# A change to a kernel

A Trainium2 kernel in Tile. Each change is traced through the code before it is run; then its result is given, and at the end why.

## The inputs

From the reference program:

~~~python
D_MODEL = 1024
BATCH = 1
SEQ = 512
DEPTH = 1
DEC_BATCH = 1
DEC_SEQ = 64
PAST_LEN = 256
CHUNK = 64
ML_HEADS = 4
ML_DHEAD = D_MODEL // ML_HEADS
ML_WIDTH = ML_HEADS * ML_DHEAD
CONV_W = 4
ATT_HEADS = 16
ATT_DHEAD = D_MODEL // ATT_HEADS
ATT_WIDTH = ATT_HEADS * ATT_DHEAD
BAND_CHUNKS = 8
MAX_REL = 128
D_FF = ((8 * D_MODEL) // 3 + 127) // 128 * 128
ALPHA = (2.0 * DEPTH) ** 0.25
BETA = (8.0 * DEPTH) ** -0.25
LN_EPS = 1e-5
NEG_INF = -1e30
SEG_SIZES = (ML_WIDTH,) * 4 + (ML_HEADS,) * 2 + (ATT_WIDTH,) * 3 + (D_MODEL,) * 2
SPLIT_IDX = [int(s) for s in np.cumsum(SEG_SIZES)[:-1]]
IN_WIDTH = int(sum(SEG_SIZES))
kernel_name = 'hybrid_streaming_mlstm_bandattn_step'
~~~

The reference program's inputs, by name, type and shape:

~~~text
x_prompt: float32 [1, 512, 1024]
x_sample: float32 [1, 64, 1024]
state_ml_conv: float32 [1, 1, 3, 2048]
state_ml_C: float32 [1, 1, 4, 256, 256]
state_ml_n: float32 [1, 1, 4, 256]
state_ml_m: float32 [1, 1, 4]
cache_att_k: float32 [1, 1, 256, 16, 64]
cache_att_v: float32 [1, 1, 256, 16, 64]
w_in: float32 [1, 1024, 9224]
b_ml_i: float32 [1, 4]
b_ml_f: float32 [1, 4]
ml_conv_w: float32 [1, 4, 2048]
ml_conv_b: float32 [1, 2048]
ml_norm_g: float32 [1, 1024]
att_rel_bias: float32 [1, 16, 257]
w_ml_proj: float32 [1, 1024, 1024]
w_att_proj: float32 [1, 1024, 1024]
w_out: float32 [1, 1024, 1024]
ffn1_w_gu: float32 [1, 1024, 5632]
ffn1_w_down: float32 [1, 2816, 1024]
ffn2_w_gu: float32 [1, 1024, 5632]
ffn2_w_down: float32 [1, 2816, 1024]
ln1_g: float32 [1, 1024]
ln1_b: float32 [1, 1024]
ln2_g: float32 [1, 1024]
ln2_b: float32 [1, 1024]
ln3_g: float32 [1, 1024]
ln3_b: float32 [1, 1024]
~~~

## The kernel

This version passes the check below. Parts that the changes do not touch are left out, as marked.

~~~python
import heapq
from collections import deque
from contextlib import ExitStack, nullcontext
import concourse.bass as bass
import concourse.tile as tile
from concourse import mybir
from concourse.masks import make_identity
from concourse._compat import with_exitstack
F32 = mybir.dt.float32
F32R = mybir.dt.float32r
I32 = mybir.dt.int32
AF = mybir.ActivationFunctionType
ALU = mybir.AluOpType
PSUM = bass.MemoryType.PSUM
P = 128
NP_ = 512
NS = 64
T = NP_ + NS
D = 1024
KT = D // P
FF = 2816
FT = FF // P
# ... lines 23 to 26 left out
ALPHA = 2.0 ** 0.25
EPS = 1e-5
# ... lines 29 to 35 left out
class Order:
# ... lines 37 to 43 left out
    def later(self, dt, fn):
        self.seq += 1
        heapq.heappush(self.heap, (self.now + dt, self.seq, fn))
    def pop(self):
        t, _, fn = heapq.heappop(self.heap)
# ... lines 49 to 60 left out
    def force(self, cond):
        while not cond():
            if self.heap:
                self.pop()
            elif next(self.bg[0][1], self) is self:
                self.bg.popleft()
# ... lines 67 to 70 left out
def tile_layer(ctx: ExitStack, tc: tile.TileContext, ins, outs):
    nc = tc.nc
    PE, ACT, DVE, POOL, SP = nc.tensor, nc.scalar, nc.vector, nc.gpsimd, nc.sync
    ctx.enter_context(tc.manual_schedule(engines={mybir.EngineType.PE}))
    od = Order()
    HALVES, BLOCKS = list(HALVES_[0]), list(BLOCKS_[0])
    later = od.later
# ... lines 78 to 90 left out
    def nm(s):
        uid[0] += 1
        return f"{s}_{uid[0]}"
    def slot(dt, pool=None, tag="s", **kw):
        return (pool or slots).tile([P, T], dt, tag=tag, name=nm(tag), **kw)
    def away(s):
        return dram.tile([P, T], F32, name=nm(s))
    def bank(tag="aux"):
        return psum.tile([P, 512], F32, tag=tag, name=nm(tag))
    def f(ap):
        return ap.bitcast(F32)
# ... lines 102 to 104 left out
    def mm(out, lhsT, rhs, start, stop, **kw):
# ... lines 106 to 115 left out
    def act(out, in_, func=AF.Copy, **kw):
        return ACT.activation(out, in_, func, **kw)
    def tt(out, a, b, op, eng=None):
        return (eng or DVE).tensor_tensor(out, a, b, op=op)
    def stt(out, a, s, b, op0, op1):
        return DVE.scalar_tensor_tensor(out=out, in0=a, scalar=s, in1=b, op0=op0, op1=op1)
# ... lines 122 to 125 left out
        return ts(out, in_, 1.0, 0.0, ALU.mult, ALU.add, eng=POOL)
# ... lines 127 to 130 left out
    HOT = 300
# ... lines 132 to 137 left out
    PIECES = {("in", 48), ("in", 40), ("in", 32)} | {(f"dn{n}", j, 0) for n in (1, 2) for j in GATED}
# ... lines 139 to 146 left out
    L_MEAN, L_STATS, L_SUMS, L_SPREAD = 300, 1440, 1300, 2300
    L_JOINT = 3200
    plan = []
    wst = {"dma": 0, "conv": 0, "taken": 0, "used": 0, "stop": 0}
# ... lines 151 to 158 left out
    def stay(c, raw):
        n = plan[c][1].shape[1]
        pieces = []
        for a in range(0, n, 512):
# ... lines 163 to 166 left out
            pieces.append((hi, lo))
        parts[c] = kept[plan[c][0]] = tuple(Stays(t) for t in zip(*pieces))
    stay_room = []
    def add_lo(lo, hi, src):
        act(lo, f(hi), scale=-1.0)
        return POOL.dma_start(lo, src, accum_op=ALU.add)
    def early(pool, key, group):
        c = [k for k, _ in plan].index(key)
        raw = wpool.tile([P, 1024], F32, tag="wr", name=nm("wr"), bufs=2)
        SP.dma_start(raw, plan[c][1])
        hi, lo = parts[c] = tuple(pool.tile([P, 1024], F32R, tag=t, name=nm(t), bufs=len(group)) for t in ("eh", "el"))
# ... lines 178 to 183 stand in the diff
        lo = wpool.tile([P, 1024], F32R, tag="wl", name=nm("wl"), bufs=NWB)
        if what in ("a", "u"):
            ds[what] = raws.pop(c)
        r1 = ds["a"]
        def put(a, t, behind=None):
            n = t.shape[1]
            ds["hi"] = act(hi[:, a:a + n], t)
            with tc.issue_after(behind.ins) if behind is not None else nullcontext():
                tt(lo[:, a:a + n], t, f(hi[:, a:a + n]), ALU.subtract)
# ... lines 193 to 201 stand in the diff
            for g in ((0,), (1,)) if single else ((0, 1),):
                for i in g:
                    tt(q[i], (r1[:, 512:], r2[:, :512])[i], r2[:, 512:], ALU.add)
                for i in g:
                    put(512 * i, q[i])
        elif what == "t":
            q = ds.pop("q")[1]
            for i, r in enumerate(ds.pop("r")):
                tt(r, q, r1[:, 512 * (1 - i):512 * (2 - i)], ALU.add)
# ... lines 211 to 222 stand in the diff
    @hot(30)
    def pump(limit=2):
        while True:
            c = wst["conv"]
            if wst["dma"] < len(plan) and plan[wst["dma"]][0] in EARLY + EARLY1:
                wst["dma"] += 1
                continue
            if c < len(plan) and plan[c][0] in EARLY + EARLY1:
                if c not in parts:
                    return
                wst["conv"] += 1
                continue
            if wst["dma"] < min(len(plan), c + 2):
                i = wst["dma"]
                if plan[i][0][0][:2] == "ds" and plan[i][0][2] in "tb":
                    wst["dma"] += 1
                    continue
                raws[i] = wpool.tile([P, 1024], F32, tag="wr", name=nm("wr"), bufs=2)
                src = plan[i][1]
                wst["load"] = SP.dma_start(raws[i][:, :src.shape[1]], src)
                wst["dma"] += 1
                continue
# ... lines 245 to 251 stand in the diff
                wst["used"] += 1
                wst["conv"] += 1
                continue
            if c < wst["stop"] and plan[c][0][0][:2] != "ds" and c < wst["taken"] + limit and wst["used"] < NWB:
                raw = raws.pop(c)
                n = plan[c][1].shape[1]
                if plan[c][0] in STAY:
                    stay(c, raw)
                    wst["conv"] += 1
# ... lines 261 to 268 left out
                else:
                    lo = wpool.tile([P, 1024], F32R, tag="wl", name=nm("wl"), bufs=NWB)
                    step = n if plan[c][0] not in PIECES else 512
                    for a in range(0, n, step):
                        front = k0a[0] if plan[c][0] == ("in", 42) else wst["sq"] if plan[c][0] == ("in", 48) else None
                        with tc.issue_after(front.ins) if front is not None else nullcontext():
                            act(hi[:, a:a + step], raw[:, a:a + step])
                        if plan[c][0] in ADDED:
                            added[plan[c][0]] = add_lo(lo[:, :n], hi[:, :n], plan[c][1])
                            continue
                        before = ds["x3"] if gated else wst.pop("behind", None)
# ... lines 280 to 288 left out
    def take(key):
        c = wst["taken"]
        assert plan[c][0] == key, (plan[c][0], key)
        wst["taken"] += 1
        if wst["conv"] <= c:
            pump(1)
        assert c in parts
        later(300, pump)
        return c
# ... lines 298 to 301 left out
    NORMAL = (((0,), (0,)), ((0,), (1,)))
# ... lines 303 to 307 left out
    class Act:
# ... lines 309 to 311 left out
        def get(self, k, hf):
            if self.ready is not None:
                od.force(lambda: (k, hf) in self.ready)
            return self.p[k]
    def gemm(tiles, xs, cbs, passes=NORMAL, tags=None):
        ids = {}
        pss = {}
        last = {}
        for p, (tl, _) in enumerate(passes):
            for t in tl:
                last[t] = p
        for p, (tl, hl) in enumerate(passes):
            nch = len(tiles[tl[0]])
            for c in range(nch):
                for t in tl:
                    if (t, c) not in ids and tiles[t][c][0][3:] == (1,) and tiles[t][c][0][:3] in kept:
                        ids[t, c] = kept[tiles[t][c][0][:3]]
                    elif (t, c) not in ids:
                        ids[t, c] = take(tiles[t][c][0])
                k0, nk = tiles[tl[0]][c][1]
                for i in range(nk):
                    k = k0 + i
                    ww = slice(i * P, (i + 1) * P)
                    st, sp = c == i == 0, c == nch - 1 and i == nk - 1
                    for t in tl:
                        wh, wl = ids[t, c] if isinstance(ids[t, c], tuple) else parts[ids[t, c]]
                        for hf in hl:
                            if (t, hf) not in pss:
                                pss[t, hf] = bank(tags[t] if tags else "mm")
                            xh, xl = xs.get(k, hf)
                            o = pss[t, hf][:, :HALVES[hf][1]]
                            mm(o, wh[:, ww], hs(xh, hf), st, False)
                            mm(o, wh[:, ww], hs(xl, hf), False, sp and wl is None)
                            if wl is not None:
                                mm(o, wl[:, ww], hs(xh, hf), False, sp)
                            od.tick()
                for t in tl:
                    if last[t] == p and not isinstance(ids[t, c], tuple):
                        done(ids[t, c])
            for t in tl:
                for hf in hl:
                    cbs[t](hf, pss[t, hf][:, :HALVES[hf][1]])
    def joined(keys, xs, cbs):
        pss = {(t, hf): bank("mm" if t == 0 else "aux")[:, :HALVES[hf][1]] for t in range(2) for hf in range(2)}
        last = len(DC) - 1
        for c, ts_ in [(c, (0, 1)) for c in range(last)] + [(last, (0,)), (last, (1,))]:
            ids = {t: take(keys[t][c]) for t in ts_}
            k0, nk = DC[c]
            for i in range(nk):
                ww = slice(i * P, (i + 1) * P)
                st, sp = k0 + i == 0, c == last and i == nk - 1
                for t in ts_:
                    wh, wl = parts[ids[t]]
                    for hf in range(2):
                        xh, xl = xs.get(k0 + i, hf)
                        mm(pss[t, hf], wh[:, ww], hs(xh, hf), st, False)
                        mm(pss[t, hf], wh[:, ww], hs(xl, hf), False, False)
                        mm(pss[t, hf], wl[:, ww], hs(xh, hf), False, sp)
                        od.tick()
            for t in ts_:
                done(ids[t])
                if c == last:
                    for hf in range(2):
                        cbs[t](hf, pss[t, hf])
    def one(key):
        return [[(key, (0, KT))]]
    w_in = ins["w_in"]
# ... lines 379 to 384 stand in the diff
            for e in range(2):
                plan.append(((f"gu{n}", j, e), ins[f"w_gu{n}"][e * FT + j]))
        stops.append(len(plan))
        order = [(j, c) for c in range(3) for j in range(2)]
        for j in DS:
            order += [(j + 1, 0), (j + 1, 2)] * (j == DS[0]) + [(j, x) for x in "autb"] + [(j, 0), (j, 2)] * (j != DL)
        order += [(j, c) for j in range(LAST[n], KT) for c in (0, 2)]
        order += [(LAST[n], c, 1) for c in (0, 2)]
        for j, c, *again in order:
            if c in ("a", "u"):
                plan.append(((f"ds{n}", j, c), ins[f"w_dn{n}"][j + (c == "u")][:, KT * P:2 * KT * P]))
                continue
            if c in ("t", "b"):
                plan.append(((f"ds{n}", j, c), None))
                continue
            k0, nk = DC[c]
            plan.append(((f"dn{n}", j, c, *again), ins[f"w_dn{n}"][j][:, k0 * P:(k0 + nk) * P]))
        stops.append(len(plan))
    def plan_in(cols_):
        for c in cols_:
            plan.append((("in", c), w_in[c]))
    plan_ffn(1)
    plan_in((48, 40, 32))
    plan.append(("if", ins["w_if"]))
    plan_in((59,))
    stops.append(len(plan))
    for j in range(1, KT):
        plan_in((*((49,) if j == 1 else ()), 40 + j, 32 + j))
    plan_in((*range(64, 70), 58))
    for j in range(0, KT, 2):
        a, b = ins["w_ap"][j], ins["w_ap"][j + 1]
        plan += [(("dsap", j, x), w) for x, w in (("a", a), ("u", b), ("b", b[:, :512]), ("t", None))]
    for h in range(4):
# ... lines 418 to 424 stand in the diff
    X = Act([(slot(F32R), slot(F32R)) for _ in range(KT)])
    first = ExitStack()
    fpool = first.enter_context(tc.tile_pool(name="first", bufs=1, side="right", reuse_waits="tile"))
    w0 = fpool.tile([P, 3, 1024], F32, name="w0")
    xr = [slot(F32) for _ in range(KT)]
    for c in range(3):
        parts[c] = tuple(wpool.tile([P, 1024], F32R, tag=t, name=nm(t), bufs=NWB) for t in ("wh", "wl"))
    wst["dma"] = wst["conv"] = wst["used"] = 3
# ... lines 433 to 436 left out
    for k0 in range(0, KT, 2):
        ww = slice(k0 * P, (k0 + 2) * P)
# ... lines 439 to 450 left out
    one_ = const.tile([P, P], F32, name="one")
    POOL.memset(one_, 1.0)
# ... lines 453 to 464 left out
    for _ in range(WARM):
        PE.matmul(idle[:, 0:P], one_, one_, start=True, stop=True)
    def split_x(hf, k):
        hi, lo = X.p[k]
# ... lines 469 to 485 left out
        act(ones_r, one_, scale=1.0 / P)
# ... lines 487 to 490 left out
    class Norm:
        def __init__(self, xs, scale, eps, gi, final=None, keep=False, away=None):
# ... lines 493 to 495 left out
            lp = self.lp = self.stack.enter_context(tc.tile_pool(name=nm("ln"), bufs=1, reuse_waits="tile"))
# ... lines 497 to 503 left out
        def cb(self, j):
            return lambda hf, ps: self.collect(j, hf, ps)
        def half(self, j, hf):
            if j not in self.d:
                self.d[j] = slot(F32)
            return hs(self.d[j], hf)
        def fetch(self, j, eng):
            self.d[j] = slot(F32)
            eng.dma_start(self.d[j], self.away[j])
        def residual(self, j, hf):
            if (j, hf) in self.prepared:
                return
            dh = self.half(j, hf)
            if self.away is not None:
                stt(dh, dh, self.scale, hs(self.c0, hf), ALU.mult, ALU.subtract)
                self.prepared.add((j, hf))
                return
            xh, xl = self.xs.p[j]
            stt(dh, hs(f(xh), hf), self.scale, hs(self.c0, hf), ALU.mult, ALU.subtract)
            stt(dh, hs(f(xl), hf), self.scale, dh, ALU.mult, ALU.add)
            self.prepared.add((j, hf))
        def collect(self, j, hf, ps):
            dh = self.half(j, hf)
            if j == 0:
                if self.away is not None:
                    stt(dh, dh, self.scale, ps, ALU.mult, ALU.add)
                else:
                    xh, xl = self.xs.p[j]
# ... lines 532 to 538 stand in the diff
                    self.rows()
# ... lines 540 to 546 stand in the diff
            stt(d, d, self.scale, self.c0, ALU.mult, ALU.subtract)
            self.prepared |= {(j, 0), (j, 1)}
        @hot(HOT)
        def take(self, j, cc, ps, op, last=False):
            d = self.d[j][:, cc]
            self.taken = tt(d, d, ps, op)
            if last:
                s1, s2 = self.s1[:, cc], self.s2[:, cc]
                sq = self.lp.tile([P, 320], F32, tag="sq", name=nm("sq"), bufs=2)[:, :HT_]
                act(sq, d, AF.Square)
                tt(s1, s1, d, ALU.add)
                tt(s2, s2, sq, ALU.add)
        @hot(HOT)
# ... lines 560 to 566 stand in the diff
            act(hs(self.c0, hf), cp[:, :n])
# ... lines 568 to 576 stand in the diff
            s1, s2 = hs(self.s1, hf), hs(self.s2, hf)
            sq = self.lp.tile([P, 320], F32, tag="sq", name=nm("sq"), bufs=2)[:, :HALVES[hf][1]]
            act(sq, dh, AF.Square)
            if j == KT - 1 and hf and self.final is not None:
                self.turned(hf, dh, sq)
# ... lines 582 to 591 stand in the diff
                for n, s in enumerate(ss):
                    mm(st[:, c:c + 1], s[:, t0:t0 + P], onec, n == 0, n == len(ss) - 1)
        def stats(self, hf):
            lp = self.lp
            s1, s2 = hs(self.s1, hf), hs(self.s2, hf)
            n, nb = HALVES[hf][1], len(BLOCKS[hf])
            bc = bank()[:, :n]
            mm(bc, ones_d, s1, True, True)
            with tc.high_priority(offset=HOT):
                mq = lp.tile([P, 320], F32, tag="sq", name=nm("mq"), bufs=2)[:, :n]
                square = act(mq, bc, AF.Square)
                stt(s2, mq, -float(KT), s2, ALU.mult, ALU.add)
                if not hf and self.gi != 1:
                    wst["sq"] = square
                    stops.pop(0)
                    wst["stop"] = stops[0]
                    later(0, pump)
            def spreads():
                st = bank()
                self.sums(hf, st, 0, (s2,))
                with tc.high_priority(offset=HOT):
                    var = lp.tile([P, 3], F32, tag="var", name=nm("var"), bufs=2)[:, :nb]
                    ts(var, st[:, 0:nb], self.eps, None, ALU.add)
                    rs, power = rsqrt_cols(lp, var, nb, f"rs{hf}")
                    dg = lp.tile([P, 320], F32, tag="sq", name=nm("dg"), bufs=2)[:, :n]
                    tt(dg[:, 0:2 * P].rearrange("p (b c) -> p b c", c=P), ident.unsqueeze(1).to_broadcast([P, 2, P]),
                       rs[:, 0:2].unsqueeze(2).to_broadcast([P, 2, P]), ALU.mult)
                    if nb == 3:
                        ts(dg[:, 2 * P:], ident[:, 64:], rs[:, 2:3], None, ALU.mult)
                later(L_SPREAD + 200 * hf, lambda: self.spread(hf, dg))
            later(L_MEAN, lambda: self.centre(hf, bc))
            later(L_SUMS + 200 * hf, spreads)
# ... lines 624 to 635 left out
        def turned(self, hf, dh, sq):
            t0 = HALVES[hf][0]
            blocks = BLOCKS[hf]
# ... lines 639 to 650 left out
            with tc.high_priority(offset=HOT):
                m = self.lp.tile([P, 3], F32, tag="m2", name=nm("m"), bufs=2)
                act(m[:, :nb], st[:, 0:nb])
                rs, _ = self.rsqrt(hf, st)
            z = {}
            for q in range(2):
                for b in range(nb):
                    z[b, q] = slot(F32)[:, :512]
                    last = stt(z[b, q], pts[b, q], m[:, b:b + 1], self.gb[q], ALU.subtract, ALU.mult)
            with tc.issue_after(last.ins):
                for (b, q), t in z.items():
                    stt(t, t, rs[:, b:b + 1], self.gb[2 + q], ALU.mult, ALU.add)
                    SP.dma_start(outs["yt"][b, :, q * 512:(q + 1) * 512], t)
        def centre(self, hf, bc):
            mb = hs(self.c0, hf)
            act(mb, bc)
            for j in range(KT):
                dh = hs(self.d[j], hf)
                tt(dh, dh, mb, ALU.subtract)
        def spread(self, hf, dg):
            rb = bank()[:, :HALVES[hf][1]]
            mm(rb, one_, dg, True, True)
            for j in range(KT):
                later(860 * j, lambda j=j: self.apply(j, hf, rb))
        def apply(self, j, hf, rb):
            if (j, 1) not in self.prepared:
# ... lines 677 to 679 left out
            dh = hs(self.d[j], hf)
            g = ccol(C_LN + self.gi * 16 + j)
            b_ = ccol(C_LN + self.gi * 16 + 8 + j)
            stt(dh, dh, g, rb, ALU.mult, ALU.mult)
            if self.final is None:
                if self.out.p[j] is None:
                    self.out.p[j] = (slot(F32R), slot(F32R))
                hi, lo = self.out.p[j]
# ... lines 688 to 695 stand in the diff
                    act(hs(hi, hf), dh, AF.Identity, bias=b_)
                    stt(hs(lo, hf), dh, b_, hs(f(hi), hf), ALU.add, ALU.subtract)
                self.out.ready.add((j, hf))
            else:
                act(dh, dh, AF.Identity, bias=b_)
                SP.dma_start(self.final[:, j, t0:t0 + n], dh)
        def close(self):
            if self.final is None:
                od.force(lambda: len(self.out.ready) == 2 * KT)
            else:
                od.drain()
            self.stack.close()
    HT_ = T // 2
    class Combos:
# ... lines 710 to 712 left out
        def tile(self):
            self.n += 1
            return slot(F32R, self.pool, "tx", bufs=self.nx) if self.n <= self.nx else slot(F32R)
        @hot(70)
        def put(self, n, i, ka, kb, room, behind=None):
            t, hi, lo = self.sums[2 * i + n], room(), room()
            act(hi, t)
            if n and i < 3:
                add_lo(lo, hi, t)
# ... lines 722 to 727 left out
        def add(self, i):
            r1, r2 = self.raw[4 + i], self.raw[i]
            a, b = slice(0, HT_), slice(HT_, T)
            u, v = self.sums[2 * i], self.sums[2 * i + 1]
            tt(u[:, a], r1[:, a], r1[:, b], ALU.subtract)
            stt(v[:, a], u[:, a], -1.0, r2[:, b], ALU.mult, ALU.subtract)
            tt(u[:, b], r2[:, b], r1[:, b], ALU.subtract)
            return stt(v[:, b], v[:, a], -1.0, r2[:, a], ALU.mult, ALU.subtract)
        @hot(80)
        def make(self, middle):
            a, b = slice(0, HT_), slice(HT_, T)
            after = None
            for n, (ka, kb) in ((1, ("t2", "t4")), (0, ("t1", "t3"))):
                for i in range(4):
                    t, hi, lo = self.sums[2 * i + n], self.tile(), self.tile()
                    with tc.issue_after(after.ins) if after is not None else nullcontext():
                        last = ACT.activation(hi, t, AF.Copy)
                        if n or i < 2:
                            add_lo(lo, hi, t)
# ... lines 747 to 749 left out
                    d[ka], d[kb] = (hi[:, a], lo[:, a]), (hi[:, b], lo[:, b])
                if n:
                    with tc.issue_after(last.ins):
                        after = middle()
            self.rest()
        def rest(self):
            a, b = slice(0, HT_), slice(HT_, T)
            for i in range(4):
                (h1, l1), (h2, l2) = self.xs.p[4 + i], self.xs.p[i]
                self.b[i].update(b11=(h1[:, a], l1[:, a]), b21=(h2[:, a], l2[:, a]), b22=(h2[:, b], l2[:, b]))
# ... lines 760 to 766 stand in the diff
            for i in range(4):
                ww = slice(half * 512 + i * P, half * 512 + (i + 1) * P)
                xh, xl = blocks[i][xk]
                for w, x in ((wh, xh), (wh, xl), (wl, xh)):
# ... lines 771 to 777 stand in the diff
        product(Y, "a", 0, "b21", True, own)
        done(ids["a"])
        step(2)
        product(X, "t", 0, "t2", False, False)
        ds["x3"] = step(3)
        product(Z, "u", 1, "t1", True, False)
        step(4)
        product(X, "u", 0, "t3", False, False)
        done(ids["u"])
        step(5)
        product(Z, "t", 1, "b22", False, own)
        done(ids["t"])
        step(6)
        product(X, "b", 0, "t4", False, True)
        done(ids["b"])
        step(7)
    class Inner(Combos):
        def __init__(self, xs, raw):
            super().__init__(xs, raw, {})
        def tile(self):
            return slot(F32R)
        def part(self, i):
            a, b = slice(0, HT_), slice(HT_, T)
            self.sums[2 * i], self.sums[2 * i + 1] = slot(F32), slot(F32)
            self.add(i)
            d = self.b.setdefault(i, {})
            for n, (ka, kb) in ((1, ("t2", "t4")), (0, ("t1", "t3"))):
# ... lines 805 to 813 left out
    class Units:
# ... lines 815 to 884 left out
        def second(self, u):
            Y = bank(u["tag"])[:, :HT_]
# ... lines 887 to 890 left out
        def run(self, tail):
            cur = ahead = None
            for j in self.js + [None]:
# ... lines 894 to 918 left out
                Z = new["Z"] = bank("mm")[:, :HT_]
# ... lines 920 to 978 left out
    class Hidden(Act):
# ... lines 980 to 994 left out
        def get(self, k, hf):
            self.upto(k + 4)
            return self.p[k]
    def down_pair(n, j, hp, inner, ln):
        A, B = slice(0, HT_), slice(HT_, T)
        def plain(t, tile_banks):
            for c in (0, 2):
# ... lines 1002 to 1004 left out
                for i in range(nk):
                    ww = slice(i * P, (i + 1) * P)
                    for ps, cc, new in tile_banks:
                        xh, xl = hp.get(k0 + i, 0)
                        for w, x in ((wh, xh), (wh, xl), (wl, xh)):
                            mm(ps, w[:, ww], x[:, cc], new and k0 + i == 0 and w is wh and x is xh,
                               c == 2 and i == nk - 1 and w is wl, skip_group_check=True)
                    od.tick()
                done(id_)
        V, W = bank()[:, :HT_], bank()[:, :HT_]
        plain(j + 1, ((V, A, True), (W, B, True)))
        X, Y, Z = bank("mm")[:, :HT_], bank("aux")[:, :HT_], bank("mm")[:, :HT_]
        def step(n):
            if n in (1, 3):
                cc, own = ((A, V), (B, W))[n // 2]
                ln.take(j, cc, X, ALU.add)
                with tc.issue_after(ln.taken.ins):
                    ln.take(j + 1, cc, own, ALU.add)
                return ln.taken
            elif n in (4, 5, 7):
                ln.take(j + 1, A if n == 7 else B, Z if n == 4 else X, ALU.subtract, n != 4)
        seven(f"ds{n}", j, inner.b, X, Y, Z, step)
        plain(j, ((Y, A, False), (Z, B, False)))
        for ps, cc in ((Y, A), (Z, B)):
            ln.take(j, cc, ps, ALU.add, True)
    def seven_alone(n, j, inner, ln):
        A, B = slice(0, HT_), slice(HT_, T)
        X, Y, Z = bank("mm")[:, :HT_], bank("aux")[:, :HT_], bank("mm")[:, :HT_]
        def step(n):
            if n in (1, 3):
                ln.take(j, (A, B)[n // 2], X, ALU.add)
                return ln.taken
            elif n in (2, 6):
                ln.take(j, (A, B)[n // 4], Y if n == 2 else Z, ALU.add)
# ... lines 1039 to 1044 stand in the diff
        with tc.tile_pool(name=nm("hr"), bufs=FT, side="right", reuse_waits="tile") as hr, \
                tc.tile_pool(name=nm("h0"), bufs=2 * NH0, side="right", reuse_waits="tile") as h0, ExitStack() as wstack:
            lastact = []
            def gate_cb(j):
                def cb(hf, ps):
                    if j not in hh:
                        hh[j] = hr.tile([P, T], F32, tag="h", name=nm("h"), bufs=FT + 1)
                    lastact[:] = [ACT.activation(hs(hh[j], hf), ps, AF.Silu)]
                return cb
            def up_cb(j):
                def cb(hf, ps):
                    with tc.issue_after(wst["lo"].ins) if prev is None and j == 0 else nullcontext():
                        tt(hs(hh[j], hf), hs(hh[j], hf), ps, ALU.mult)
                return cb
            def key(j, e):
                return [((f"gu{n}", j, e), (0, KT))]
            combos = Combos(xs, raw, [hr.tile([P, T], F32, tag="h", name=nm("h"), bufs=FT + 1) for _ in range(8)])
            j0 = CL[n]
            un = GateUp(n, j0, hr, None, None, combos)
            def weights():
                un.wp = wstack.enter_context(tc.tile_pool(name=nm("sw"), bufs=1, side="right", reuse_waits="tile"))
                un.load(j0)
                un.load(j0 + 1)
            if prev is None:
                for i in range(4):
                    with tc.issue_after(wst["behind"].ins):
                        combos.last = wst["behind"] = combos.add(i)
                gemm([key(0, 0), key(0, 1), key(1, 0)], xs, [gate_cb(0), up_cb(0), gate_cb(1)], WAVE3,
# ... lines 1073 to 1085 left out
            with wstack, tc.tile_pool(name=nm("st"), bufs=1, side="right", reuse_waits="tile") as un.tp, \
                    tc.tile_pool(name=nm("sx"), bufs=1, side="right", reuse_waits="tile") as sx:
# ... lines 1088 to 1109 left out
                        combos.put(0, i, "t1", "t3", combos.tile, un.lo)
# ... lines 1111 to 1120 left out
            with tc.tile_pool(name=nm("h1"), bufs=n1, side="right", reuse_waits="tile") as h1, \
                    tc.tile_pool(name=nm("hc"), bufs=n2, side="right", reuse_waits="tile") as hc:
                hp_.pools[1:3] = (h1, "hb", n1), (hc, "hc", n2)
                hp_.upto(7)
                ln = Norm(xs, 2.0 * ALPHA, 4.0 * EPS, gi, final, keep=final is None,
                          away=[ins["xT"][:, k] for k in range(KT)] if prev is None else XD)
# ... lines 1127 to 1132 left out
                ds["room"] = hr.tile([P, T], F32, tag="h", name=nm("q"), bufs=FT + 1)[:, :512]
# ... lines 1134 to 1152 left out
    H = ln1.out
    gstack = ExitStack()
    gp = gstack.enter_context(tc.tile_pool(name="gate", bufs=1, side="right", reuse_waits="tile"))
# ... lines 1156 to 1160 left out
    tp = tstack.enter_context(tc.tile_pool(name="gtmp", bufs=1, side="right", reuse_waits="tile"))
# ... lines 1162 to 1164 left out
    li, fx, t2, t3 = (tp.tile([4, T], F32, name=s) for s in ("li", "fx", "t2", "t3"))
    t1 = rows[0:4, :]
# ... lines 1167 to 1196 left out
        yield act(t1, t1, AF.Exp, scale=-1.0)
# ... lines 1198 to 1240 left out
    opool = []
    astack = ExitStack()
    OT = []
    apool = [None]
    NK = T + NPAST
    def out_cb(t, key, j):
        def cb(hf, ps):
            with tc.issue_after(k0a[0].ins) if j == 1 and key == "v" else nullcontext():
                act(hs(t, hf), ps)
            if hf == 1:
                SP.dma_start(outs[key][:, j, :], t)
# ... lines 1252 to 1363 left out
    def att_core(j, st):
# ... lines 1365 to 1369 left out
        def softmax(sc, mx, w, then, dt=3000):
            act(sc[:, :w], sc[:, :w], AF.Exp, scale=-1.0, bias=mx[:, 0:1], accum_out=mx[:, 2:3])
            @hot(300)
            def scale():
# ... lines 1374 to 1461 left out
    stp = pstack.enter_context(tc.tile_pool(name="st", bufs=1, side="right", reuse_waits="tile"))
    e1 = pstack.enter_context(tc.tile_pool(name="early1", bufs=1, side="right", reuse_waits="tile"))
    cw = pstack.enter_context(tc.tile_pool(name="cw", bufs=1, side="right", reuse_waits="tile"))
# ... lines 1465 to 1511 left out
    with tc.tile_pool(name="cx", bufs=1, side="right", reuse_waits="tile") as cx:
# ... lines 1513 to 1515 left out
        def room():
            free[0] -= 1
            return slot(F32R) if free[0] >= 0 else combos.tile()
# ... lines 1519 to 1543 left out
    opool.append(ostack.enter_context(tc.tile_pool(name="op", bufs=8, reuse_waits="tile")))
    apool[0] = astack.enter_context(tc.tile_pool(name="att", bufs=1, reuse_waits="tile"))
# ... lines 1546 to 1566 left out
        with tc.high_priority(offset=120):
# ... lines 1568 to 1585 left out
    for j in range(KT):
# ... lines 1587 to 1592 left out
        if j == 3:
            od.drain()
# ... lines 1595 to 1597 left out
            dkp = dkstack.enter_context(tc.tile_pool(name="dk", bufs=1, side="right", reuse_waits="tile"))
            ospool = tc.tile_pool(name="os", bufs=32, reuse_waits="tile")
            osp = ostack.enter_context(ospool)
            gap = ostack.enter_context(tc.tile_pool(name="ga", bufs=4, reuse_waits="tile"))
            OS = Act()
            osq = []
            def os_split():
# ... lines 1605 to 1614 left out
                for i in range(4):
                    r1, r2 = OT[4 + i], OT[i]
# ... lines 1617 to 1647 left out
    def ap_pair(j):
        A, B = slice(0, HT_), slice(HT_, T)
        X, Y, Z = bank("mm")[:, :HT_], bank("aux")[:, :HT_], bank("mm")[:, :HT_]
        g1, g2 = sg[j], sg[j + 1]
        o1, o2 = slot(F32, opool[0], "o"), slot(F32, opool[0], "o")
        def step(n):
            if n in (1, 3, 4):
                with tc.high_priority(offset=100):
                    act(*{1: (o1[:, A], X), 3: (o1[:, B], X), 4: (o2[:, B], Z)}[n], scale=-1.0 if n == 4 else 1.0)
            elif n in (2, 5, 6):
                with tc.high_priority(offset=60):
                    o, ps = {2: (o1[:, A], Y), 5: (o2[:, B], X), 6: (o1[:, B], Z)}[n]
                    tt(o, o, ps, ALU.subtract if n == 5 else ALU.add)
                    if n == 5:
                        tt(g2[:, B], g2[:, B], o2[:, B], ALU.mult)
                    if n == 6:
                        tt(g1, g1, o1, ALU.mult)
                        SP.dma_start(MD[j], g1)
            else:
                with tc.high_priority(offset=60):
                    stt(g2[:, A], X, -1.0, g2[:, A], ALU.mult, ALU.mult)
                    SP.dma_start(MD[j + 1], g2)
# ... lines 1670 to 1675 left out
    od.drain()
# ... lines 1677 to 1679 left out
    sgp = gstack.enter_context(tc.tile_pool(name="sg0", bufs=4, side="right", reuse_waits="tile"))
    hstack = ExitStack()
    hp = hstack.enter_context(tc.tile_pool(name="hp", bufs=8, reuse_waits="tile"))
    HF = []
    mstack = ExitStack()
    mp = mstack.enter_context(tc.tile_pool(name="ml", bufs=1, reuse_waits="tile"))
# ... lines 1686 to 1689 left out
    hf_ = mp.tile([P, 5, 258], F32, name="hf")
# ... lines 1691 to 1702 left out
    def conv_start(ct):
        def cb(hf, ps):
            if hf == 0:
                DVE.tensor_copy(R[:, 515:518], cols[:, C_HIST + 3 * ct:C_HIST + 3 * ct + 3])
                with tc.high_priority(offset=120):
                    act(R[:, 3:259], ps)
            else:
                with tc.high_priority(offset=120):
                    act(R[:, 259:515], ps[:, :256])
                    act(R[:, 518:582], ps[:, 256:320])
                POOL.tensor_copy(conv_st[:, ct, 0:3], R[:, 512:515])
                POOL.tensor_copy(conv_st[:, ct, 3:6], R[:, 579:582])
        return cb
    def conv_rest(ct, scale, room, tail=None):
# ... lines 1717 to 1721 left out
        hi, lo = room(), room()
# ... lines 1723 to 1743 left out
    def load_c0(h):
        c0 = mp.tile([P, 516], F32, tag="c0", name=nm("c0"))
# ... lines 1746 to 1748 left out
    def ml_kq(h):
# ... lines 1750 to 1752 left out
        for e in range(2):
            ct = 8 + 2 * h + e
            cb = conv_start(ct)
# ... lines 1756 to 1791 left out
        for e in range(2):
            ct = 2 * h + e
            cb = conv_start(ct)
            gemm(one(("in", ct)), H, [cb])
            _, hi, lo = conv_rest(ct, 1.0, lambda: slot(F32R, mp, "qk", bufs=4), qtail[:, e, :])
# ... lines 1797 to 1799 left out
    def ml_decay(h, st):
# ... lines 1801 to 1803 left out
        with tc.high_priority(offset=120):
            act(wdb, mb[:, 0:66])
        st["wdb"] = wdb
        c0, c0v = st.pop("c0", None) or load_c0(h)
# ... lines 1808 to 1851 left out
    def ml_late(h, st):
        W, (c0, ch, cl), wdb, qs_ = st["W"], st["C"], st["wdb"], st["qs"]
# ... lines 1854 to 1915 left out
        def norm():
# ... lines 1917 to 1925 left out
            rs, _ = rsqrt_cols(mp, var, 5, "mrs")
# ... lines 1927 to 1960 left out
    mg = Act()
# ... lines 1962 to 1965 left out
    od.space = 380
# ... lines 1967 to 1973 left out
    od.space = 0
    od.drain()
    SP.dma_start(outs["conv"], conv_st)
    mstack.close()
    rstack = ExitStack()
    mgp = rstack.enter_context(tc.tile_pool(name="mg", bufs=16, side="right", reuse_waits="tile"))
    hts = ExitStack()
    htp = hts.enter_context(tc.tile_pool(name="ht", bufs=16, side="right", reuse_waits="tile"))
    gmp = hts.enter_context(tc.tile_pool(name="gm", bufs=4, reuse_waits="tile"))
    HT = Act()
    def ht_split():
        for o in HF:
            hi, lo = slot(F32R, htp, "H"), slot(F32R, htp, "H")
            act(hi, o)
            yield tt(lo, o, f(hi), ALU.subtract)
            HT.p.append((hi, lo))
        for c in raw:
            yield act(sg[c], sg[c], AF.Sigmoid)
            gated.append(c)
# ... lines 1993 to 1995 left out
    od.bg.append((1300, ht_split()))
    matt = [slot(F32) if j < 4 else slot(F32, gmp, "gm") for j in range(KT)]
    for m, d in zip(matt, MD):
        SP.dma_start(m, d)
    for j in range(4):
        sg[j] = slot(F32, sgp, "sg")
        SP.dma_start(sg[j], GD[j])
    gate(7, None, "s", AF.Sigmoid)
    od.force(lambda: len(HT.p) == KT)
    def mp_cb(j):
        def cb(hf, ps):
            od.force(lambda: j in gated)
            s, m = hs(sg[j], hf), hs(matt[j], hf)
            tt(s, s, ps, ALU.mult)
            tt(m, m, s, ALU.add, POOL)
            if len(mg.p) <= j:
                mg.p.append((slot(F32R, mgp, "mg"), slot(F32R, mgp, "mg")))
# ... lines 2013 to 2031 stand in the diff
    ln3 = ffn(ln2.out, 2, 2, ln2.d, outs["y"], ln2)
    ln3.close()
_OUTS = (("y", (P, KT, HALVES_[1][0][1])), ("yt", (2, P, D)), ("conv", (P, 16, 6)), ("pC", (4, P, 2, 258)), ("sC", (4, P, 2, 258)), ("m", (4, 2)),
         ("k", (P, KT, T)), ("v", (P, KT, T)))
def kernel(**inputs):
    import numpy as np
# ... lines 2038 to 2051 left out
    for i in range(3):
        cols[:, C_LN + 16 * i:C_LN + 16 * i + 8] = colvec(a[f"ln{i + 1}_g"][0])
        cols[:, C_LN + 16 * i + 8:C_LN + 16 * i + 16] = colvec(a[f"ln{i + 1}_b"][0])
# ... lines 2055 to 2064 left out
    c0 = np.zeros((4, P, 2, 258), np.float32)
    c0[..., :256] = a["state_ml_C"][0, 0].reshape(4, 2, P, 256).transpose(0, 2, 1, 3)
    c0[..., 256] = a["state_ml_n"][0, 0].reshape(4, 2, P).transpose(0, 2, 1)
# ... lines 2068 to 2080 left out
        "w_o": wtiles(a["w_out"][0]),
# ... lines 2082 to 2088 left out
    feed, ins = {}, {}
    for k, v in arrays.items():
        feed[f"in_{k}"] = v
        ins[k] = nc.dram_tensor(f"in_{k}", v.shape, mybir.dt.from_np(v.dtype), kind="ExternalInput").ap()
# ... lines 2093 to 2112 left out
~~~

## The check

Each version is built for the chip and then run in the instruction-level simulator with its race detector on. The run must end, and the outputs must be finite and agree with the reference within bounds. A version can fail by a data race, a semaphore race, a deadlock, NaN or inf, wrong values, a read of memory that it has not written, or a refusal by the build. The simulator fills memory that was never written with NaN and refuses most reads of bytes that still belong to an earlier tile. Tile gives a tile its slot at its first write; tiles of one tag take their slots in the order in which the code first writes them, while other ready work may be reordered; a deadlock over slots is found when the kernel is built.

## Change 1, to the kernel above

~~~diff
--- before.py
+++ after.py
@@ -178,6 +178,7 @@
         act(hi, raw)
         add_lo(lo, hi, plan[c][1])
     ds = {}
+    rooms = [None]
     def split_ds(c):
         what = plan[c][0][2]
         hi = wpool.tile([P, 1024], F32R, tag="wh", name=nm("wh"), bufs=NWB)
@@ -193,9 +194,11 @@
         if what == "a":
             put(0, r1)
         elif what == "u":
-            own = plan[c][0][0] == "dsap" and plan[c][0][1] > 0
-            room = lambda: (slot(F32, opool[0], "o") if own else slot(F32))[:, :512]
-            single = plan[c][0][0] != "dsap" and plan[c][0][1] > DS[0]
+            out = plan[c][0][0] == "dso"
+            own = plan[c][0][0] == "dsap" and plan[c][0][1] > 0 or out
+            room = lambda: rooms[0].tile([P, 512], F32, tag="rm", name=nm("rm")) if out else \
+                (slot(F32, opool[0], "o") if own else slot(F32))[:, :512]
+            single = plan[c][0][0] not in AUBT and plan[c][0][1] > DS[0]
             q = ds["q"] = [ds["room"]] * 2 if single else [room() for _ in range(2)]
             ds["r"] = [room() for _ in range(2)] if own else [q[1]] * 2
             r2 = ds["u"]
@@ -211,12 +214,12 @@
                 q = r
                 put(512 * i, r)
             ds["t", plan[c][0][1]] = ds["hi"]
-            if plan[c][0][0] == "dsap":
+            if plan[c][0][0] in AUBT:
                 del ds["a"]
         else:
             x1 = ds.pop("x1", None)
             put(0, ds.pop("u")[:, :512], x1)
-            if plan[c][0][0] != "dsap":
+            if plan[c][0][0] not in AUBT:
                 del ds["a"]
             ds["go"] = False
         parts[c] = (hi, lo)
@@ -245,7 +248,9 @@
             gated = c < len(plan) and plan[c][0][0][:2] == "dn" and plan[c][0][1] in GATED and plan[c][0][2:] == (0,)
             if gated and not ds.get("x3"):
                 return
-            if c < wst["stop"] and plan[c][0][0][:2] == "ds" and plan[c][0][2] == "b" and plan[c][0][0] != "dsap" and not ds.get("go"):
+            if c < wst["stop"] and plan[c][0][0][:2] == "ds" and plan[c][0][2] == "b" and plan[c][0][0] not in AUBT and not ds.get("go"):
+                return
+            if c < len(plan) and plan[c][0][0] == "dso" and rooms[0] is None:
                 return
             if c < wst["stop"] and plan[c][0][0][:2] == "ds" and c < wst["taken"] + 4 and wst["used"] < NWB:
                 split_ds(c)
@@ -379,6 +384,8 @@
     DC = ((0, 8), (8, 8), (16, 6))
     DS = (2, 4, 6)
     DL = 6
+    OP = (1, 3)
+    AUBT = ("dsap", "dso")
     stops = []
     def plan_ffn(n):
         for j in range(CL[n]):
@@ -418,7 +425,11 @@
         plan_in((8 + 2 * h, 9 + 2 * h, 2 * h, 2 * h + 1, *FILL[h]))
     plan_in((63,))
     plan += [(("mp", j), ins["w_mp"][j]) for j in range(KT)]
-    plan += [(("o", j), ins["w_o"][j]) for j in range(KT)]
+    plan.append((("o", 0), ins["w_o"][0]))
+    for j in OP:
+        a, b = ins["w_o"][j], ins["w_o"][j + 1]
+        plan += [(("dso", j, x), w) for x, w in (("a", a), ("u", b), ("b", b[:, :512]), ("t", None))]
+    plan += [(("o", j), ins["w_o"][j]) for j in (5, 6, 7)]
     plan_ffn(2)
     stops.append(len(plan))
     wst["stop"] = stops[0]
@@ -532,7 +543,7 @@
                     stt(dh, hs(f(xh), hf), self.scale, ps, ALU.mult, ALU.add)
                     stt(dh, hs(f(xl), hf), self.scale, dh, ALU.mult, ALU.add)
                 self.prepared.add((j, hf))
-                later(2800, lambda: self.shift(hf, dh))
+                later(1600 if self.gi == 1 else 2800, lambda: self.shift(hf, dh))
             else:
                 od.force(lambda: (j, hf) in self.prepared)
                 if j == KT - 1 and self.final is not None and hf == 0:
@@ -540,7 +551,7 @@
                 with tc.high_priority(offset=HOT):
                     tt(dh, ps, dh, ALU.add)
                     self.moments(j, hf, dh)
-                if j < KT - 1 and (self.away is None or j + 1 not in DS):
+                if j < KT - 1 and self.gi != 1 and (self.away is None or j + 1 not in DS):
                     self.residual(j + 1, hf)
         def whole(self, j):
             d = self.d[j]
@@ -560,7 +571,7 @@
         def shift(self, hf, dh):
             n = HALVES[hf][1]
             cp = bank()
-            dr = self.lp.tile([P, 320], F32R, tag="dr", name=nm("dr"))[:, :n] if self.away is None else \
+            dr = self.lp.tile([P, 320], F32R, tag="dr", name=nm("dr"))[:, :n] if self.gi == 1 else \
                 self.lp.tile([P, 320], F32R, tag="sq", name=nm("dr"), bufs=2)[:, :n]
             act(dr, dh)
             mm(cp[:, :n], ones_r, dr, True, True)
@@ -568,9 +579,16 @@
             tt(dh, dh, hs(self.c0, hf), ALU.subtract)
             act(hs(self.s1, hf), dh)
             act(hs(self.s2, hf), dh, AF.Square)
-            self.residual(1, hf)
+            if self.gi != 1:
+                self.residual(1, hf)
             self.shifted.add(hf)
-            if self.away is not None and hf == 1:
+            if self.gi == 1 and hf == 1:
+                d = self.d[OP[0]][:, HT_:]
+                stt(d, d, self.scale, self.c0[:, HT_:], ALU.mult, ALU.subtract)
+                self.prepared |= {(OP[0], 0), (OP[0], 1)}
+                for j in range(OP[0] + 1, KT):
+                    later(600 + 2000 * (j - 2), lambda j=j: self.whole(j))
+            elif self.away is not None and hf == 1:
                 for j in range(2, DL):
                     later(600 if j < 4 else 12000, lambda j=j: self.whole(j))
         def moments(self, j, hf, dh):
@@ -582,10 +600,10 @@
                 return
             tt(s1, s1, dh, ALU.add)
             last = tt(s2, s2, sq, ALU.add)
-            if j == KT - 1 and self.away is not None:
+            if j == KT - 1 and self.gi != 1:
                 wst["behind"] = last
             if j == KT - 1:
-                later(L_JOINT if hf and self.away is not None else L_STATS, lambda: self.stats(hf))
+                later(L_JOINT if hf and self.gi != 1 else L_STATS, lambda: self.stats(hf))
         def sums(self, hf, st, q, ss):
             for i, t0 in enumerate(BLOCKS[hf]):
                 c = 3 * q + i
@@ -688,8 +706,10 @@
                 if self.keep:
                     with tc.issue_after(self.rounded.ins) if self.rounded is not None else nullcontext():
                         act(dh, dh, AF.Identity, bias=b_)
-                    if self.away is None:
+                    if self.gi == 1:
                         SP.dma_start(XD[j][:, t0:t0 + n], dh)
+                    elif hf:
+                        POOL.dma_start(XD[j], self.d[j])
                     self.rounded = act(hs(hi, hf), dh)
                     tt(hs(lo, hf), dh, hs(f(hi), hf), ALU.subtract)
                 else:
@@ -760,7 +780,7 @@
     def seven(name, j, blocks, X, Y, Z, step, own=False):
         ids = {}
         def product(ps, what, half, xk, start, stop):
-            for w in "aubt" if name == "dsap" else "autb":
+            for w in "aubt" if name in AUBT else "autb":
                 if what not in ids and w not in ids:
                     ids[w] = take((name, j, w))
             wh, wl = parts[ids[what]]
@@ -771,7 +791,7 @@
                     mm(ps, w[:, ww], x, start and i == 0 and w is wh and x is xh, stop and i == 3 and w is wl,
                        skip_group_check=True)
                 od.tick()
-        own = own or name == "dsap"
+        own = own or name in AUBT
         product(X, "a", 1, "b11", True, False)
         ds["x1"] = step(1)
         ds["go"] = True
@@ -1039,6 +1059,26 @@
             elif n in (4, 5, 7):
                 ln.take(j + 1, A if n == 7 else B, Z if n == 4 else X, ALU.subtract)
         seven(f"ds{n}", j, inner.b, X, Y, Z, step, True)
+    def out_pair(j, blocks, ln):
+        A, B = slice(0, HT_), slice(HT_, T)
+        X, Y, Z = bank("mm")[:, :HT_], bank("aux")[:, :HT_], bank("mm")[:, :HT_]
+        def step(n):
+            if n == 1 and j == OP[0]:
+                d = ln.d[j][:, A]
+                with tc.high_priority(offset=HOT):
+                    stt(d, d, ln.scale, X, ALU.mult, ALU.add)
+            elif n in (1, 3):
+                ln.take(j, (A, B)[n // 2], X, ALU.add)
+            elif n in (2, 6):
+                if n == 2 and j == OP[0]:
+                    od.force(lambda: 1 in ln.shifted)
+                    d = ln.d[j][:, A]
+                    with tc.high_priority(offset=HOT):
+                        tt(d, d, ln.c0[:, A], ALU.subtract)
+                ln.take(j, (A, B)[n // 4], Y if n == 2 else Z, ALU.add, True)
+            else:
+                ln.take(j + 1, A if n == 7 else B, Z if n == 4 else X, ALU.subtract, n != 4)
+        seven("dso", j, blocks, X, Y, Z, step)
     XD = [away("xd") for _ in range(KT)]
     def ffn(xs, n, gi, raw, final=None, prev=None):
         hh = {}
@@ -2013,19 +2053,49 @@
             hi, lo = mg.p[j]
             act(hs(hi, hf), m)
             tt(hs(lo, hf), m, hs(f(hi), hf), ALU.subtract)
+            if hf and j > 3:
+                if j < KT - 1:
+                    later(600, lambda: combine(j - 4))
+                else:
+                    combine(3)
         return cb
+    MB = [{} for _ in range(4)]
+    def combine(i):
+        a, b = slice(0, HT_), slice(HT_, T)
+        r1, r2 = matt[4 + i], matt[i]
+        (h1, l1), (h2, l2) = mg.p[4 + i], mg.p[i]
+        d = MB[i]
+        d.update(b11=(h1[:, a], l1[:, a]), b21=(h2[:, a], l2[:, a]), b22=(h2[:, b], l2[:, b]))
+        tt(r1[:, a], r1[:, a], r1[:, b], ALU.subtract)
+        tt(r1[:, b], r2[:, b], r1[:, b], ALU.subtract)
+        stt(r2[:, b], r1[:, a], -1.0, r2[:, b], ALU.mult, ALU.subtract)
+        stt(r2[:, a], r2[:, b], -1.0, r2[:, a], ALU.mult, ALU.subtract)
+        for r, ka, kb in ((r2, "t4", "t2"), (r1, "t1", "t3")):
+            hi, lo = slot(F32R), slot(F32R)
+            act(hi, r)
+            if i < 3:
+                add_lo(lo, hi, r)
+            else:
+                tt(lo, r, f(hi), ALU.subtract)
+            d[ka], d[kb] = (hi[:, a], lo[:, a]), (hi[:, b], lo[:, b])
     for j in range(KT):
         gemm(one(("mp", j)), HT, [mp_cb(j)])
     hts.close()
     hstack.close()
     gate_close = gstack.close
-    ln2 = Norm(H, ALPHA, EPS, 1, keep=True)
+    rooms[0] = rstack.enter_context(tc.tile_pool(name="rm", bufs=4, side="right", reuse_waits="tile"))
+    ln2 = Norm(H, ALPHA, EPS, 1, keep=True, away=XD)
+    for j in range(3):
+        ln2.fetch(j, SP)
+    for j in range(3, KT):
+        later(4000 + 1000 * j, lambda j=j: ln2.fetch(j, SP))
     estack = ExitStack()
     epool = estack.enter_context(tc.tile_pool(name="early", bufs=1, reuse_waits="tile"))
     for i, key in enumerate(EARLY):
         later(4000 + 6800 * i, lambda key=key: early(epool, key, EARLY))
-    for j in range(5):
-        gemm(one(("o", j)), mg, [ln2.cb(j)])
+    gemm(one(("o", 0)), mg, [ln2.cb(0)])
+    for j in OP:
+        out_pair(j, MB, ln2)
     gemm([[(("o", j), (0, KT))] for j in (5, 6, 7)], mg, [ln2.cb(j) for j in (5, 6, 7)], SKEW3, ["mm", "mm", "aux"])
     rstack.close()
     gate_close()
~~~

### Trace

1. Inventory, in diff order.
- `rooms = [None]` holds a pool later. `split_ds` gives key "dso" four [P,512] F32 tiles of tag "rm". `del ds["a"]` now tests `AUBT`.
- `pump`: "b" of "dso" is not gated on `go`; "dso" returns while `rooms[0] is None`.
- Constants `OP=(1,3)` and `AUBT`. The plan becomes o0, dso1 a,u,b,t, dso3 a,u,b,t, o5, o6, o7.
- `Norm`: tests on `away` become tests on `gi`; shift delay is 1600 for gi 1; shift prepares d[1] B and schedules `whole` for 2..7; moments and stats are keyed on gi.
- `apply`: for gi 0 `POOL.dma_start(XD[j], self.d[j])` when hf is 1.
- `seven`: "aubt" order and `own` for `AUBT`. New `out_pair`. New `combine`, `MB`. The tail has the "rm" pool, `away=XD`, fetches, and two `out_pair` calls.

2. Does `combine` form the same combinations as `Combos.add`?
- There: u_a = r1a−r1b, v_a = −u_a−r2b, u_b = r2b−r1b, v_b = −v_a−r2a. In `make`, t2=v_a, t4=v_b, t1=u_a, t3=u_b.
- Here: r1[a] = r1a−r1b (t1). r1[b] = r2b−r1b, with r2b and r1b both still original (t3). r2[b] = −r1[a]−r2b = v_a (t2). r2[a] = −r2[b]−r2a = v_b (t4).
- The loop `(r2, "t4", "t2")` gives columns a to t4 and b to t2, and `(r1, "t1", "t3")` agrees. The swapped order is intended and right.

3. Does combining destroy `matt` before `mp_cb` has rounded it?
- `combine(i)` needs mg.p[i] and mg.p[4+i] with both halves. It is queued only at `hf and j > 3`, after the hi and lo writes of j. i=0,1,2 follow j=4,5,6; i=3 runs at once.
- matt[4..7] lie in `gmp`, closed by `hts.close()`. combine(2) is queued 600 after tile 6, and tile 7 has 16 ticks of three matmuls of hundreds of columns. The body of `tick` is left out, but the 6800 spacing of `early` against one weight tile points to about 400 per tick, so it pops before the close.

4. Weight side: do "a","u" of dso match "dsap"?
- Both use `a, b = w[j], w[j+1]`, "b" is `b[:, :512]`, and "t" has None. Loads skip "tb". X starts with "a" half 1 against b11, which is mg[4+i]; half 1 is k 4..7. These agree.
- `room()` is called four times per pair, two for q and two for r, equal to bufs=4. Pair 3 reuses the tiles after pair 1's "t" put, which depends on nothing in pair 3.
- `take` order: product 1 takes a; product 3 wants "t" and takes u, b, t in plan order. The a raw is kept until "t", and `del ds["a"]` follows there.
- The pool is set before `out_pair`, and take(("o",0)) precedes any dso, so the `rooms[0] is None` return cannot make `assert c in parts` fail.

5. XD: who writes it before `ln2.fetch`? ln1 has gi 0 and `keep=final is None`, so its `apply` stores the whole d[j] at hf 1.
- Was hf 0 applied by then? Stats for hf 0 start at 1440 after its collect; those for hf 1 start 3200 after a later collect, and spread adds 200 more. With equal 860·j offsets, hf 0 of each j comes first. The stored value follows `act(dh, dh, AF.Identity, bias=b_)`, so both halves are final.
- ln3 has keep False and stores nothing. ln2 overwrites XD half by half after the fetches were traced; Tile orders those accesses.
- ln2 scales it by ALPHA in `collect`, `shift`, `whole`, or the first step.

6. Is d[j] present when `whole(j)` pops? Take construction as time 0.
- o0's second half ends near 6500, shift(1) near 8100, whole(2) near 8700, whole(3) near 10700, whole(7) near 18700.
- Fetches 0..2 are immediate; fetch 3 pops at 7000 and fetch 7 at 11000. Even shift(1) at 6000 would put whole(3) at 8600. The heap pops by time, so `od.force` does not invert them.

7. Row j=1 by hand.
- step(1): d[1][A] = ALPHA·d + X. The shift of half 1 touches only `[:, HT_:]`, so A is not scaled twice in either order.
- step(2): `od.force(lambda: 1 in ln.shifted)`, A −= c0[A], then take Y with last=True. Half 0's shift was queued earlier, so c0, s1 and s2 cover all of A, which may straddle the halves.
- step(3) adds X to B, prepared in shift(1). step(6) adds Z and sums B. Every column is summed once.
- Row 2: steps 4 and 5 subtract on B with last at 5; step 7 handles A. whole(2) precedes step 4, which is twelve ticks or more past its product 1. Its banks, columns and signs are the same as in `seven_alone`.
- Row 3: whole(3) is long before out_pair(3), near 17000. Row 4 likewise.

8. Rows 5..7 go through `collect`, which forces `(j, hf) in self.prepared`; only `whole` supplies that now, and it is queued for 2..7. Row 0's moments come from shift. Stats for gi 1 keep L_STATS as before, since away None and gi 1 coincided earlier.

9. PSUM: Y holds an aux bank while step(2) may force shift(1), which needs another aux for cp. Is there a second? `joined` holds two aux banks at once, so yes. cp's matmul depends on d[0] only, not on Y's drain. No cycle.

10. Tag "wr" has bufs=2, and `early` allocates a third raw while two raws of dso are held. Its DMA waits for the release of one of these raws, which follows dso's splits. None of that needs the early tile. Could a fetch queued on SP behind it close a cycle? fetch 0..2 are traced earlier, and o0 with pair 1 needs no later fetch. For the second `early`, at 10800, fetches 3 to 6 precede it and the held raws are released by pair 3's splits. No cycle appears.

11. Slots: H is no longer read for the residual, which frees 16 tiles, and `MB` uses 16. With eight d tiles the demand resembles the old H plus d, while `out` comes after MB's last reads. "rm" adds 8 KiB after `ht`, `hp` and `gm` (28 tiles of 2304 bytes) close. The full total is left out and cannot be formed.

12. Operands: `add_lo(lo, hi, r)` has the form that `Combos.put` uses, with POOL issuing the accumulating DMA as the Trainium skill's DMA page requires. POOL touches no PSUM. The new DVE stt has one PSUM input.

13. Weighing: no fault was found. The riskiest access is row 1's half-prepared d, closed by the force on `ln.shifted`; next is the fetch before `whole`, closed by the delays. Remaining doubt lies in unseen slot counts and space. The forecast is a pass.

Verdict before the run: it passes the check (chance of passing: 77 in 100).

### Result

The version passed the check.

## Why change 1 passed

A near version read memory that it had not written, or went out of bounds:

~~~text
RuntimeError: Attempt to read data for sbuf tensor c0_2218_14103 (id: 1604) accessed memory that's potentially conflicting with
  - og_1684_10826 (line 95, id: 1251)
~~~

From that version to this one:

~~~diff
--- before.py
+++ after.py
@@ -1068,8 +1068,12 @@
                 with tc.high_priority(offset=HOT):
                     stt(d, d, ln.scale, X, ALU.mult, ALU.add)
-                    tt(d, d, ln.c0[:, A], ALU.subtract)
             elif n in (1, 3):
                 ln.take(j, (A, B)[n // 2], X, ALU.add)
             elif n in (2, 6):
+                if n == 2 and j == OP[0]:
+                    od.force(lambda: 1 in ln.shifted)
+                    d = ln.d[j][:, A]
+                    with tc.high_priority(offset=HOT):
+                        tt(d, d, ln.c0[:, A], ALU.subtract)
                 ln.take(j, (A, B)[n // 4], Y if n == 2 else Z, ALU.add, True)
             else:
~~~

The weakest place is row 1 of the first `out_pair`. `step(1)` runs four ticks after `gemm(one(("o", 0)), ...)` ends, but `c0` is first written by `act(hs(self.c0, hf), cp[:, :n])` in `shift`, queued `later(1600 ...)` after the half of row 0 that it serves.

The near version subtracted `ln.c0[:, A]` in `step(1)`. Nothing had forced the shift, so a read in the code's order came before the write. The message fits: `c0_2218_14103` was read while its bytes still belonged to `og_1684_10826`. It names no reader, and `load_c0` also makes tiles called `c0`. But the only lines that differ move the subtract of `ln.c0[:, A]` and put a force before it, and with them the version passes, so the tile is the `c0` of `ln2`.

This version leaves only the scale and add of X in `step(1)` and puts `od.force(lambda: 1 in ln.shifted)` before the subtract in `step(2)`. `self.shifted.add(hf)` stands after the write of `c0`. Half 1 is forced because A is `slice(0, HT_)`, 288 columns. If half 0 has 256 columns, as `act(R[:, 3:259], ps)` suggests, A ends inside half 1.

The deciding rule, that most reads of bytes that still belong to another tile are refused, comes from the check and the message.

The trace in hindsight. The forecast was right. Step 7 decided it: it found the force on `ln.shifted` before the subtract and the columns of A that may straddle the halves, and the last step names that access as the riskiest. Step 6's "ends near 6500" and step 3's "about 400 per tick" are guesses. Step 11's slot balance rests on unseen totals. The pass settles, for build and simulator, the fetch before `whole`, the space, and the absence of a slot deadlock in steps 9 and 10. It settles nothing about the chip.

To carry over. When a deferred callback is the first writer of a tile and a change adds an earlier consumer, check that the callback has run, by a force or by its delay, for every half the consumer's columns touch, before the read is issued.
